# A change to a kernel

A Trainium2 kernel in raw Bass. Each change is traced through the code before it is run; then its result is given, and at the end why.

## The inputs

From the reference program:

~~~python
D_MODEL = 1024
BATCH = 1
SEQ = 256
DEPTH = 1
DEC_BATCH = 8
DEC_SEQ = 8
PAST_LEN = 2048
PAGE_SIZE = 128
MIX_WIDTH = D_MODEL
MOBA_HEADS = 8
MOBA_HEAD_DIM = 64
D_MOBA = MOBA_HEADS * MOBA_HEAD_DIM
MOBA_BLOCK = 256
MOBA_TOPK = 3
Q_BLOCK = 32
ROPE_THETA = 500000.0
ROPE_DIMS = MOBA_HEAD_DIM // 4
GLA_HEADS = 4
GLA_DK = 64
GLA_DV = 128
D_GLA_K = GLA_HEADS * GLA_DK
D_GLA = GLA_HEADS * GLA_DV
GLA_GATE_RANK = 16
GLA_GATE_NORM = 16.0
GLA_CHUNK = 64
D_FF = 2816
N_SUBLAYERS = 3
ALPHA = (2.0 * DEPTH) ** 0.25
BETA = (8.0 * DEPTH) ** -0.25
LN_EPS = 1e-5
RMS_EPS = 1e-6
MIX_COLS = (D_MOBA, D_MOBA, D_MOBA, D_GLA_K, D_GLA_K, D_GLA, D_GLA, GLA_GATE_RANK)
MIX_SPLITS = tuple(int(s) for s in np.cumsum(MIX_COLS)[:-1])
D_MIX_IN = int(sum(MIX_COLS))
kernel_name = 'hybrid_moba_gla_macaron_step'
_drawn_inputs = setup_inputs
def setup_inputs(seed: int = 0) -> dict:
    key = jax.random.key(seed)
    ks = jax.random.split(key, 21)
    n_pages = PAST_LEN // PAGE_SIZE
    n_phys = (DEC_BATCH * n_pages * 5) // 4
    def nrm(k, shape, scale):
        return jax.random.normal(k, shape, jnp.float32) * scale
    page_table = jax.random.permutation(ks[5], n_phys)[:DEC_BATCH * n_pages]
    page_table = page_table.reshape(DEC_BATCH, n_pages).astype(jnp.int32)
    return {
        'x_prompt': nrm(ks[0], (BATCH, SEQ, D_MODEL), 1.0),
        'x_sample': nrm(ks[1], (DEC_BATCH, DEC_SEQ, D_MODEL), 1.0),
        'cache_k': nrm(ks[2], (DEPTH, n_phys, PAGE_SIZE, MOBA_HEADS, MOBA_HEAD_DIM), 1.0),
        'cache_v': nrm(ks[3], (DEPTH, n_phys, PAGE_SIZE, MOBA_HEADS, MOBA_HEAD_DIM), 1.0),
        'state_gla': nrm(ks[4], (DEPTH, DEC_BATCH, GLA_HEADS, GLA_DK, GLA_DV), 1.0),
        'page_table': page_table,
        'c_prompt': nrm(ks[6], (BATCH, D_MODEL), 1.0),
        'c_sample': nrm(ks[7], (DEC_BATCH, D_MODEL), 1.0),
        'w_ada': nrm(ks[8], (DEPTH, D_MODEL, 3 * N_SUBLAYERS * D_MODEL), 0.5 * D_MODEL ** -0.5),
        'b_ada': nrm(ks[9], (DEPTH, 3 * N_SUBLAYERS * D_MODEL), 0.01),
        'ln_g': 1.0 + nrm(ks[10], (DEPTH, N_SUBLAYERS, D_MODEL), 0.01),
        'ln_b': nrm(ks[11], (DEPTH, N_SUBLAYERS, D_MODEL), 0.01),
        'w_ffn1_in': nrm(ks[12], (DEPTH, D_MODEL, 2 * D_FF), D_MODEL ** -0.5),
        'w_ffn1_out': nrm(ks[13], (DEPTH, D_FF, D_MODEL), BETA * D_FF ** -0.5),
        'w_mix_in': nrm(ks[14], (DEPTH, D_MODEL, D_MIX_IN), D_MODEL ** -0.5),
        'w_gk_up': nrm(ks[15], (DEPTH, GLA_GATE_RANK, D_GLA_K), GLA_GATE_RANK ** -0.5),
        'b_gk': nrm(ks[16], (DEPTH, D_GLA_K), 0.1),
        'gla_norm_g': 1.0 + nrm(ks[17], (DEPTH, GLA_DV), 0.01),
        'w_mix_out': nrm(ks[18], (DEPTH, MIX_WIDTH, D_MODEL), BETA * MIX_WIDTH ** -0.5),
        'w_ffn2_in': nrm(ks[19], (DEPTH, D_MODEL, 2 * D_FF), D_MODEL ** -0.5),
        'w_ffn2_out': nrm(ks[20], (DEPTH, D_FF, D_MODEL), BETA * D_FF ** -0.5),
    }
def setup_inputs(seed=0):
    import zlib
    import numpy as np
    out = dict(_drawn_inputs(seed))
    spreads = {}
    factors = {'ln_g': 3.106, 'gla_norm_g': 200.0, 'cache_v': 15.89, 'ln_b': 5.512, 'cache_k': 4.979}
    for name, (base, spread) in spreads.items():
        noise = np.random.default_rng([zlib.crc32(name.encode()), seed]).standard_normal(out[name].shape)
        drawn = base * np.exp(spread * noise) if base else spread * noise
        out[name] = __import__('jax').numpy.asarray(drawn.astype(out[name].dtype))
    for name, factor in factors.items():
        out[name] = (out[name] * factor).astype(out[name].dtype)
    return out
~~~

## The kernel

This version passes the check below. Parts that the changes do not touch are left out, as marked.

~~~python
from contextlib import ExitStack
import numpy as np
import concourse.bass as bass
from concourse import mybir
F32 = mybir.dt.float32
F32R = mybir.dt.float32r
I32 = mybir.dt.int32
ALU = mybir.AluOpType
ACT = mybir.ActivationFunctionType
X_AXIS = mybir.AxisListType.X
P = 128
D = 1024
KT = D // P
S = 256
NB, T = 8, 8
NS = NB * T
N = S + NS
TILES = [(0, P), (P, P), (S, NS)]
FF = 2816
FC = FF // P
H, HD = 8, 64
HP = H // 2
# ... lines 23 to 39 left out
NPAIR = NB // 2
# ... lines 41 to 47 left out
A1, F1, O1, A2, MI, MO, F2, O2, END = 0, 8, 52, 68, 74, 86, 90, 112, 128
MI_TILES = [0, 1, 2, 3, 6, 7, 4, 5, 8, 9, 10, 11]
EARLY_SLOT = (2, 1)
MO_BANKS = [0, 3, 5, 0]
READ = {"F1": 1, "O1": 23, "MI": 31, "MO": 43, "F2": 47, "O2": 69}
def landed_need(n):
    if MO <= n < MO + 2:
        return 32
    return 32 * sum(1 for m in range(n % R, n + 1, R) if not MO <= m < MO + 2)
# ... lines 57 to 114 left out
for _i in range(NPAIR):
    _m = 4 * _i + 3
    FILLS += point_fills(_m) + point_fills(_m + 1)
    if _i:
        PAGE_GROUPS += [("v", _i - 1, g, 1) for g in range(4)]
        FILLS += [("pick", _i - 1)]
    FILLS += [("p", _i, q) for q in range(5)]
    for _j in range(4):
        if _i + 1 < NPAIR:
# ... lines 124 to 127 left out
PAGE_GROUPS += [("v", NPAIR - 1, g, 1) for g in range(4)]
FILLS += [("pick", NPAIR - 1)]
# ... lines 130 to 135 left out
    queue, last, buf, before = [(MI + x) % R for x in range(R)] + [IN_H], {}, [], []
# ... lines 137 to 167 left out
def shape_constants():
    p = np.arange(P)
    parts = {}
    parts["ident"] = np.eye(P)
# ... lines 172 to 197 left out
    own = np.full((P, NPAIR, NS), NEG)
    for r in range(P):
        for i in range(NPAIR):
# ... lines 201 to 205 left out
    f = np.arange(HP * 2 * T)[None]
# ... lines 207 to 234 left out
def layer_kernel(nc, a, o):
    ctx = ExitStack()
    with ctx:
        def sb(name, shape, dt=F32, where=ctx):
            return where.enter_context(nc.sbuf_tensor(name, shape, dt))
        def sem(name):
            return ctx.enter_context(nc.semaphore(name))
# ... lines 242 to 250 left out
        kT = sb("kT", [P, 2, HP, 512])
# ... lines 252 to 258 left out
        Hh = sb("Hh", [P, KT, N], F32R)
        Hl = sb("Hl", [P, KT, N], F32R)
        mod = sb("mod", [P, NM * KT, NC])
        cpk = sb("cpk", [P, KT, 32])
        arow = sb("arow", [P, 2, 256])
# ... lines 264 to 275 left out
        Qz = sb("Qz", [P, NB, HP, 32])
        knew = sb("knew", [P, HP, NS])
# ... lines 278 to 289 left out
            M = sb("M", [P, NCH, N], F32, mixer)
            W = sb("W", [P, WORK], F32, mixer)
            small = sb("small", [P, 192], F32, mixer)
        B = [ctx.enter_context(nc.psum_tensor(f"B{i}", [P, 512], F32)) for i in range(8)]
        OB = 2
        low_mo = Gh[:, :, :].rearrange("p c n -> p (c n)")[:, SLOT:2 * SLOT]
        def split_view(t, n, kind):
            v = t[:, wbuf(n), :]
            if n == MO + 1 and t is wl:
                v = low_mo
            if kind == "ffn_in":
                return v.rearrange("p (a k f) -> p a k f", a=2, k=KT)
            if kind == "wide":
                return v.rearrange("p (k f) -> p k f", k=KT)
            if kind == "ffn_out":
                return v[:, 0:11 * P].rearrange("p (k f) -> p k f", k=11)
            raise ValueError(kind)
        def raw_view(n):
            if n == MO:
                return M[:, :, :].rearrange("p c n -> p (c n)")[:, 0:SLOT]
            return W[:, 0:SLOT] if n == MO + 1 else raw[:, n % R, :]
        def landing(n):
            return landed_mo[n - MO] if MO <= n < MO + 2 else landed[n % R]
        def page_at(b, j):
            if b == IN_H:
                half = (pages_h, pages_l)[j // 2][:, HP:KT, :].rearrange("p c n -> p (c n)")
                return half[:, 512 * (j % 2):512 * (j % 2) + 512]
            if b == IN_M:
                return M[:, :, :].rearrange("p c n -> p (c n)")[:, 512 * j:512 * j + 512]
            if b == IN_W:
                return W[:, 512 * j:512 * j + 512]
            return ring[:, 4 * b + j, :]
        def tb(key):
            return B[BANK[FILL_AT[key]]][:, :]
        taken = [0]
        def cut(w):
            taken[0] += w
            assert taken[0] <= WORK
            return W[:, taken[0] - w:taken[0]]
        vn = cut(3 * 512).rearrange("p (t f) -> p t f", t=3)
        att = cut(3 * 512).rearrange("p (t h i) -> p t h i", t=3, h=GH)
        vgn = cut(3 * 512).rearrange("p (t f) -> p t f", t=3)
        kn = cut(3 * 512).rearrange("p (t f) -> p t f", t=3)
        st = cut(NB * GP * GV).rearrange("p (b c v) -> p b c v", b=NB, c=GP)
        stp = cut(GP * GV).rearrange("p (c v) -> p c v", c=GP)
        bb = cut(2 * N).rearrange("p (c n) -> p c n", c=2)
        Zf = Z[:, :, :].rearrange("p k n -> p (k n)")
        pp = [Zf[:, 384 * i:384 * (i + 1)] for i in range(4)]
        ppT = [Zf[:, 384 * i:384 * (i + 1)] for i in (4, 5)]
        tD, tE, tQ, tK = [Zf[:, 640 * i:640 * (i + 1)].rearrange("p (c n) -> p c n", c=2) for i in range(4)]
        att01 = M[:, CV:CV + 4, :].rearrange("p c n -> p (c n)")[:, 0:512].rearrange("p (h i) -> p h i", h=GH)
        masked = st[:, :, :, :].rearrange("p b c v -> p (b c v)")[:, 0:1024].rearrange("p (t h i) -> p t h i", t=2, h=GH)
        kdn = kn[:, :, 0:256]
        kdm = kn[0:NS, 0:2, 256:512]
        gv = Zf[:, 0:4 * N]
        gtmp = M[:, CQG:CQG + 4, :].rearrange("p c n -> p (c n)")
        gsq = [sg[:, 0, :], hf[:, 0, :], sg[:, 1, :], hf[:, 1, :]]
        prob_own, PT_own, om = arow[:, 0, 0:P], arow[:, 0, P:2 * P], arow[:, 1, :]
        qgT, kgT, ggT = M[:, CQG:CQG + 2, :], M[:, CKG:CKG + 2, :], M[:, CGG:CGG + 4, :]
        eb = rstd[:, 0:2 * NS].rearrange("p (c n) -> p c n", c=2)
        gate, rank, bmax, nbias, sums = (small[:, 0:8], small[:, 8:16], small[:, 16:25], small[:, 25:34],
                                         small[:, 34:43])
        mneg, ssum, rinv = small[:, 43:44], small[:, 44:45], small[:, 45:46]
        wins, ties = [small[:, 64 + 64 * x:128 + 64 * x].rearrange("p (n m) -> p n m", n=NBLK) for x in range(2)]
        own_mask = C("own").rearrange("p (i s) -> p i s", i=NPAIR)
        tie_mask = C("tie").rearrange("p (n m) -> p n m", n=NBLK)
        gmask = C("gmask").rearrange("p (l i) -> p l i", l=5)
        landed = [sem(f"landed_{i}") for i in range(R)]
        landed_mo = [sem(f"landed_mo_{i}") for i in range(2)]
        page_landed = [sem(f"page_landed_{i}") for i in range(GROUPS + 3)]
        hi_ready, lo_ready = sem("hi_ready"), sem("lo_ready")
        used = sem("used")
        s_c, s_prm, s_x, s_cst = sem("c_landed"), sem("prm_landed"), sem("x_landed"), sem("cst_landed")
        s_early = sem("early_cst_landed")
        s_gla, s_pg = sem("gla_landed"), sem("pages_landed")
        act_step, dve_step, pool_step = sem("act_step"), sem("dve_step"), sem("pool_step")
        c_sig, c_silu, c_T, c_ready, c_zero = sem("c_sig"), sem("c_silu"), sem("c_T"), sem("c_ready"), sem("c_zero")
        prm_T, x_T, x_copied = sem("prm_T"), sem("x_T"), sem("x_copied")
        out_read = sem("out_read")
        ada_row, ada_comb = sem("ada_row"), sem("ada_comb")
        hs_ready, h_ready, hh_ready, hl_ready = sem("hs_ready"), sem("h_ready"), sem("hh_ready"), sem("hl_ready")
        sig_ready, g_ready = sem("sig_ready"), sem("g_ready")
        z_ready, zsum_ready = sem("z_ready"), sem("zsum_ready")
        mean_ready, d_ready, sq_ready, sq_used = sem("mean_ready"), sem("d_ready"), sem("sq_ready"), sem("sq_used")
        std_ready = sem("std_ready")
        rg_hi, rg_lo, mi_sig = sem("rg_hi"), sem("rg_lo"), sem("mi_sig")
        roped, mod_ready = sem("roped"), sem("mod_ready")
        new_ready = sem("new_ready")
        ps_max, ps_exp, ps_norm, po_hi = sem("ps_max"), sem("ps_exp"), sem("ps_norm"), sem("po_hi")
        g_abs, g_ln, g_D, g_e, g_qk = sem("g_abs"), sem("g_ln"), sem("g_D"), sem("g_e"), sem("g_qk")
        g_eb, kd_diff, g_kd, kd_ready, att_ready = (sem("g_eb"), sem("kd_diff"), sem("g_kd"), sem("kd_ready"),
                                                    sem("att_ready"))
        go_sq, go_r, go_o, go_hi, go_done = sem("go_sq"), sem("go_r"), sem("go_o"), sem("go_hi"), sem("go_done")
        x_scaled, x_final, rows_zero = sem("x_scaled"), sem("x_final"), sem("rows_zero")
        sp_half, km_ready = sem("sp_half"), sem("km_ready")
        q_zero, q_ready, pad_zero = sem("q_zero"), sem("q_ready"), sem("pad_zero")
# ... lines 386 to 391 stand in the diff
        Y_BANKS = [B[4], B[5], B[6], B[0], B[1], B[2]]
        Y_GROUPS = [(half, t) for half in range(2) for t in range(3)]
        Y_ON_ACT = (3, 5)
        def y_copies(n, act):
            return sum(1 for m in range(n + 1) if (m in Y_ON_ACT) == act)
        class Steps:
            def __init__(self, eng, s):
                self.eng, self.s, self.base, self.k = eng, s, 0, 0
            def __call__(self, ins):
                ins.then_inc(self.s, 1)
                self.k += 1
                self.eng.wait_ge(self.s, self.base + self.k)
        class At:
            def __init__(self, n0=0, i=0, step=0):
                self.n0, self.i = n0 + i * step, None
            def __call__(self, f, off=0):
                return f(self.n0 + off)
        def split_through(n):
            return parts_before(n + 1)
        block = ctx.enter_context(nc.Block())
        @block.sync
        def _(sp):
            ada = a["w_ada"].rearrange("(k p) f -> p k f", p=P)
            ffn_in = [a[w].rearrange("(k p) (h f) -> p k h f", p=P, h=2) for w in ("w_ffn1_in", "w_ffn2_in")]
            ffn_out = [a[w].rearrange("(k p) f -> p k f", p=P) for w in ("w_ffn1_out", "w_ffn2_out")]
            mix_in = a["w_mix_in"].rearrange("(k p) f -> p k f", p=P)
            mix_out = a["w_mix_out"].rearrange("(k p) f -> p k f", p=P)
            def wait_used(n):
                kind, i, g, bi = PAGE_GROUPS[n]
# ... lines 421 to 424 left out
            def wait_free(t):
                n = t.n0
                if n == MO:
                    wait_used(LAST_GROUP[IN_M])
                elif n == MO + 1:
                    wait_used(LAST_GROUP[IN_W])
                elif MO + 2 <= n < F2 + 2:
                    wait_used(LAST_GROUP[n % R])
                elif n >= R and is_ada(n - R):
                    sp.wait_ge(used, n - R + 1)
                elif n >= R:
                    sp.wait_ge(lo_ready, t(split_through, -R))
            def load_wide(t, src, c):
# ... lines 438 to 440 left out
                for ks in (slice(0, 4), slice(4, 8)):
# ... lines 442 to 464 left out
            def load_pages(n):
# ... lines 466 to 474 left out
                elif b == IN_H:
                    sp.wait_ge(used, MI + 12)
# ... lines 477 to 492 left out
            sp.dma_start(xn[0:NS, 2, :], a["x_sample"]).then_inc(s_x, 16)
# ... lines 494 to 513 left out
            for n in range(len(PAGE_GROUPS)):
                for k in range(2):
                    if n == len(PAGE_GROUPS) - 8 + 3 * k:
                        load_wide(At(MO + k), mix_out, 256 * k)
                load_pages(n)
            for k in range(2, 4):
                load_wide(At(MO + k), mix_out, 256 * k)
            for k in range(2):
                load_ffn_in(At(F2 + k), ffn_in[1], P * k)
            for i in range(5):
                for j in range(4):
                    load_ffn_in(At(F2 + 2 + j, i, 4), ffn_in[1], i * 512 + P * (2 + j))
# ... lines 526 to 528 left out
            for n, (half, t) in enumerate(Y_GROUPS):
# ... lines 530 to 534 left out
                fs = slice(512 * half, 512 * half + 512)
                dst = o["y_prompt"][t0:t0 + tn, fs] if t < 2 else o["y_sample"][:, fs]
                sp.dma_start(dst, xn[0:tn, t, fs]).then_inc(y_stored, 16)
# ... lines 538 to 540 left out
        def _(pe):
            ident = C("ident")
# ... lines 543 to 546 left out
            def product(out, t, high, low, xh, xl, start, stop, low_waited):
# ... lines 548 to 553 left out
                for k, w in enumerate(low):
                    m = pe.matmul(out, w, xh[k], start=False, stop=stop and k == last)
                return m
            def first_slot(t, kind, b0, s):
                vh, vl = split_view(wh, t.n0, kind), split_view(wl, t.n0, kind)
# ... lines 559 to 561 left out
                for h in range(2):
                    for k in range(KT):
# ... lines 564 to 566 left out
                        pe.matmul(B[b0 + h][:, 0:N], part(vh, h, k), Hh[:, k, :], start=(k == 0), stop=False)
                        pe.matmul(B[b0 + h][:, 0:N], part(vh, h, k), Hl[:, k, :], start=False, stop=False)
                wait_low(t)
                for h in range(2):
                    for k in range(KT):
                        m = pe.matmul(B[b0 + h][:, 0:N], part(vl, h, k), Hh[:, k, :], start=False, stop=(k == KT - 1))
                m.then_inc(used, 1)
            def pair_slot(t, kind, b0):
                vh, vl = split_view(wh, t.n0, kind), split_view(wl, t.n0, kind)
                wait_high(t)
                xh, xl = [Hh[:, k, :] for k in range(KT)], [Hl[:, k, :] for k in range(KT)]
                for h in range(2):
                    if kind == "ffn_in":
                        high, low = [vh[:, h, k, :] for k in range(KT)], [vl[:, h, k, :] for k in range(KT)]
                    else:
                        fs = slice(h * P, (h + 1) * P)
                        high, low = [vh[:, k, fs] for k in range(KT)], [vl[:, k, fs] for k in range(KT)]
                    m = product(B[b0 + h][:, 0:N], t, high, low, xh, xl, True, True, h == 1)
                m.then_inc(used, 1)
            def early_slot(k):
                t = At(MO + k)
                vh, vl = split_view(wh, t.n0, "wide"), split_view(wl, t.n0, "wide")
                parts = [(c, 0, N) for c in range(HP, KT)] + [(c, 0, S) for c in range(HP)]
                wait_high(t)
                for h in range(2):
                    for c, lo, hi in parts:
                        out, w = B[MO_BANKS[k] + h][:, lo:hi], vh[:, c, h * P:(h + 1) * P]
                        pe.matmul(out, w, Hh[:, c, lo:hi], start=(c == HP), stop=False)
                        pe.matmul(out, w, Hl[:, c, lo:hi], start=False, stop=False)
                wait_low(t)
                for h in range(2):
                    for c, lo, hi in parts:
                        pe.matmul(B[MO_BANKS[k] + h][:, lo:hi], vl[:, c, h * P:(h + 1) * P], Hh[:, c, lo:hi],
                                  start=False, stop=False)
# ... lines 601 to 613 stand in the diff
                ks = range(11 * half, 11 * half + 11)
                product(B[bank][:, 0:N], t, [vh[:, k, :] for k in range(11)], [vl[:, k, :] for k in range(11)],
                        [Gh[:, k, :] for k in ks], [Gl[:, k, :] for k in ks],
                        half == 0, half == 1, False).then_inc(used, 1)
            def ada_slot(n):
                pair, half = divmod(ADA_AT[n], 2)
                v = raw[:, n % R, :].rearrange("p (k f) -> p k f", k=4)
                if half == 0 and pair >= 2:
                    pe.wait_ge(ada_row, pair - 1)
                pe.wait_ge(landed[n % R], landed_need(n))
                for k in range(4):
                    m = pe.matmul(B[4 + pair % 2][32 * k:32 * k + 32, :], cpk[:, 4 * half + k, :], v[:, k, :],
                                  start=(half == 0), stop=(half == 1))
                m.then_inc(used, 1)
            def ada_turn(pair, bank, tile):
                pe.wait_ge(ada_row, pair + 1)
                for h in range(4):
                    col = NC * (tile + h)
                    m = pe.matmul(B[bank][:, col:col + NC], arow[:, h // 2, h % 2 * P:(h % 2 + 1) * P],
                                  C("comb"), start=True, stop=True)
                m.then_inc(ada_comb, 1)
            def hidden_out(base, read):
                for i in range(4):
                    for j in range(4):
                        if j % 2 == 0:
                            pe.wait_ge(out_read, i * 2 + (read + j // 2 - 1))
                        hidden_slot(At(base + j, i, 4), j % 2, j // 2)
            def keep_busy(bank, n):
                for _ in range(n):
                    pe.matmul(bank[:, :], ident, cst[:, 0:512], start=True, stop=True)
# ... lines 644 to 659 left out
            def x_tile(k):
# ... lines 661 to 664 left out
                for t, (t0, tn) in enumerate(TILES):
                    m = pe.transpose(B[(2 + k) % 4][:, t0:t0 + tn], xn[0:tn, t, k * P:(k + 1) * P],
                                     ident[0:tn, 0:tn])
# ... lines 668 to 670 left out
            for k in range(KT):
                m = pe.transpose(B[0][:, NC * k:NC * (k + 1)], crow[:, k * P:(k + 1) * P], ident[0:NC, 0:NC])
            m.then_inc(c_T, 1)
            pe.wait_ge(c_ready, 1)
            for k in range(8):
                ada_slot(A1 + k)
                if k == 4:
                    pe.wait_ge(s_prm, 16 * len(PRM_ROWS))
                    pe.transpose(B[1][:, 0:NPRM], prow[:, :], ident[0:NPRM, 0:NPRM]).then_inc(prm_T, 1)
# ... lines 680 to 714 left out
            def turn_bank(key):
# ... lines 716 to 721 left out
                return tb(key)
# ... lines 723 to 730 left out
            def turn_keys(i, j, bi):
                at = wait_pages(("k", i, j, bi))
                for p in range(4):
                    bank = turn_bank(("k", i, j, bi, p))
                    for c in range(HP):
                        m = pe.transpose(bank[:, c * P:(c + 1) * P], at[p][:, c * P:(c + 1) * P], ident)
                    m.then_inc(tp_filled, 1)
            def scores(i, j):
                if 4 * i + j >= 2:
                    pe.wait_ge(s_act, 4 * i + j - 1)
                for bi in range(2):
                    wait_act(("k", i, j, bi, 3))
                    wait_dve(("k", i, j, bi, 3))
                    for c in range(HP):
# ... lines 745 to 747 left out
            def own_scores(i):
                bank = turn_bank(("own", i))
                for bi in range(2):
                    for c in range(HP):
                        m = pe.matmul(bank[32 * c:32 * c + 32, 0:NS], Qz[:, 2 * i + bi, c, :], knew[:, c, :],
                                      start=(bi == 0), stop=(bi == 1))
                m.then_inc(tp_filled, 1)
            def turn_probs(i):
                for q in range(5):
                    bank = turn_bank(("p", i, q))
                    pe.wait_ge(exp_done, 9 * i + min(2 * q + 2, 9))
                    if q < 4:
                        for p in range(4):
                            at = (4 * q + p) * P
                            m = pe.transpose(bank[:, p * P:(p + 1) * P], prob[:, at:at + P], ident)
                    else:
                        m = pe.transpose(bank[:, 0:P], prob_own, ident)
                    m.then_inc(tp_filled, 1)
            def values(i, bi, g):
                out = B[OB][:, bi * P:(bi + 1) * P]
# ... lines 768 to 775 left out
                for p in range(4):
                    for c in range(HP):
# ... lines 778 to 780 left out
                if g == 3:
                    wait_dve(("p", i, 4))
                    for c in range(HP):
# ... lines 784 to 786 left out
            def pick_heads(i):
                bank = turn_bank(("pick", i))
                pe.wait_ge(om_ready, i + 1)
                for bi in range(2):
                    m = pe.matmul(bank[:, 0:HP * 2 * T], om[:, bi * P:(bi + 1) * P], C("sel"), start=(bi == 0),
                                  stop=(bi == 1))
                m.then_inc(tp_filled, 1)
            def prompt_scores(h):
                bank = turn_bank(("ps", h))
                rows = slice(HD * (h % 2), HD * (h % 2) + HD)
# ... lines 797 to 799 left out
            def turn_prompt(h):
                bank = turn_bank(("pt", h))
                pe.wait_ge(ps_norm, h + 1)
                for c in range(3):
                    m = pe.transpose(bank[:, c * P:(c + 1) * P], pp[h % 4][:, c * P:(c + 1) * P], ident)
                m.then_inc(tp_filled, 1)
            def prompt_values(c):
                bank = turn_bank(("po", c))
                wait_act(("pt", 2 * c + 1))
                for hh in range(2):
                    o_ = bank[HD * hh:HD * hh + HD, :]
                    vs, pT = slice((2 * c + hh) * HD, (2 * c + hh + 1) * HD), ppT[hh]
# ... lines 812 to 815 left out
            def level(lv):
# ... lines 817 to 819 left out
                for t in tiles:
                    t0 = TILES[t][0]
                    i0 = t0 if lv < 5 else P
                    for h in range(GH):
                        rows = slice(GK * (h % 2), GK * (h % 2) + GK)
# ... lines 825 to 829 left out
                if lv == 0:
                    banks = [turn_bank(("ga2", odd)) for odd in range(2)]
                    for h in range(GH):
                        rows = slice(GK * (h % 2), GK * (h % 2) + GK)
                        m = pe.matmul(banks[h % 2][0:NS, h // 2 * P:h // 2 * P + NS], tK[rows, h // 2, S:N],
# ... lines 835 to 837 left out
            def gla_out(h):
# ... lines 839 to 842 left out
                rows, c, vs = slice(GK * (h % 2), GK * (h % 2) + GK), h // 2, slice(h * GV, (h + 1) * GV)
# ... lines 844 to 846 left out
                pe.matmul(out[:, S:N], vgn[:, 2, vs], att[:, 2, h, 0:NS], start=True, stop=False)
                for b in range(NB):
                    bs = slice(S + T * b, S + T * (b + 1))
# ... lines 850 to 855 left out
            def turn_kd():
                bank = turn_bank(("kd", 0))
                pe.wait_ge(kd_ready, 1)
                for t in range(2):
                    for c in range(GP):
                        m = pe.transpose(bank[:, 256 * t + c * P:256 * t + (c + 1) * P],
                                         tK[:, c, t * P:(t + 1) * P], ident)
                m.then_inc(tp_filled, 1)
                bank = turn_bank(("kd", 1))
                for c in range(GP):
                    m = pe.transpose(bank[0:NS, c * P:(c + 1) * P], tK[:, c, S:N], ident)
                m.then_inc(tp_filled, 1)
            def state_prompt():
                bank = turn_bank(("sp",))
                wait_act(("kd", 0))
                for c in range(GP):
                    cs = slice(c * 256, (c + 1) * 256)
# ... lines 873 to 876 left out
            def state_sample(b):
                bank = turn_bank(("ss", b))
                pe.wait_ge(km_ready, b + 1)
                for c in range(GP):
                    cs = slice(c * 256, (c + 1) * 256)
                    m = pe.matmul(bank[:, cs], kdm[:, b % 2, c * P:(c + 1) * P], vgn[0:NS, 2, cs],
# ... lines 883 to 909 left out
            def gates():
# ... lines 911 to 913 left out
                for k in range(KT):
                    pe.matmul(rg[0:RANK, 0:N], wrgh[:, k, :], Hh[:, k, :], start=(k == 0), stop=False)
                    pe.matmul(rg[0:RANK, 0:N], wrgh[:, k, :], Hl[:, k, :], start=False, stop=False)
                    m = pe.matmul(rg[0:RANK, 0:N], wrgl[:, k, :], Hh[:, k, :], start=False, stop=(k == KT - 1))
# ... lines 918 to 928 left out
            def turn_back(name, base):
                for t, (t0, tn) in enumerate(TILES):
                    bank = turn_bank((name, t))
                    for x in range(4):
                        m = pe.transpose(bank[0:tn, x * P:(x + 1) * P], M[:, base + x, t0:t0 + tn], ident)
# ... lines 934 to 982 left out
            for i in range(NPAIR):
                m0 = 4 * i + 3
                point(m0)
                if i:
                    for g in range(4):
                        values(i - 1, 1, g)
                point(m0 + 1)
                if i:
                    pick_heads(i - 1)
                turn_probs(i)
                for j in range(4):
                    if i + 1 < NPAIR:
                        if j == 3:
                            own_scores(i + 1)
                        turn_keys(i + 1, j, 0)
                        turn_keys(i + 1, j, 1)
                    if i == NPAIR - 1 and j == EARLY_SLOT[0]:
                        pe.wait_ge(go_done, 1)
                        wait_dve(("po", HP - 1))
                        early_slot(0)
                    values(i, 0, j)
                    if i + 1 < NPAIR:
                        if j < 2:
                            point(m0 + 2 + j)
                        scores(i + 1, j)
            for g in range(4):
                if g == EARLY_SLOT[1]:
                    early_slot(1)
                values(NPAIR - 1, 1, g)
            pick_heads(NPAIR - 1)
# ... lines 1013 to 1018 stand in the diff
            norm_mean(1)
            norm_var(1)
            keep_busy(B[2], 12)
            pe.wait_ge(out_read, READ["F2"])
            first_slot(At(F2), "ffn_in", 0, 2)
            pair_slot(At(F2 + 1), "ffn_in", 2)
            for i in range(5):
                for j in range(4):
                    pe.wait_ge(out_read, i * 4 + (READ["F2"] + j + 1))
                    pair_slot(At(F2 + 2 + j, i, 4), "ffn_in", 2 * (j % 2))
            pe.wait_ge(g_ready, 2 * FC)
            hidden_out(O2, READ["O2"])
            norm_mean(2)
            norm_var(2)
            keep_busy(B[2], 6)
            for n, (half, t) in enumerate(Y_GROUPS):
                t0, tn = TILES[t]
                for k in range(4 * half, 4 * half + 4):
                    if t == 0:
                        pe.wait_ge(x_final, k + 1)
                    m = pe.transpose(Y_BANKS[n][0:tn, (k % 4) * P:(k % 4 + 1) * P], X[:, k, t0:t0 + tn], ident)
                m.then_inc(y_T, 1)
        @block.scalar
        def _(act):
            step = Steps(act, act_step)
            def act_(out, in_, func=ACT.Copy, **kw):
                return act.activation(out, in_, func, **kw)
            def high(t):
                n = t.n0
                act.wait_ge(landing(n), landed_need(n))
                if before_refill(n):
                    act.wait_ge(used, before_refill(n))
                act_(wh[:, wbuf(n), :], raw_view(n)).then_inc(hi_ready, 1)
            def round_input(s, lo=0, hi=KT):
                src = scaled if s else Z
                act.wait_ge(hs_ready, s + 1 + (1 if s or lo else 0))
                act_(Hh[:, lo:hi, S:N], src[:, lo:hi, S:N]).then_inc(hh_ready, 1)
                for k in range(lo, hi):
                    act.wait_ge(h_ready, KT * s + k + 1)
                    if s:
                        act_(Hh[:, k, 0:S], src[:, k, 0:S], ACT.Identity, bias=mod[:, 3 * s * KT + k, 0:1]
                             ).then_inc(hh_ready, 1)
                    else:
                        act_(Hh[:, k, 0:S], src[:, k, 0:S]).then_inc(hh_ready, 1)
# ... lines 1063 to 1079 left out
            def ada_rows(pair, last):
                act.wait_ge(used, last + 1)
                if pair >= 1:
                    act.wait_ge(ada_comb, pair)
                act_(arow[:, :, :].rearrange("p a f -> p (a f)"), B[4 + pair % 2][:, :]).then_inc(ada_row, 1)
# ... lines 1085 to 1097 left out
            for i in range(11):
                for j in range(2):
                    act.wait_ge(used, F1 + 4 * i + 2 * j + 1)
# ... lines 1101 to 1119 left out
            def keys_act(i, j, bi):
                for p in range(4):
                    key = ("k", i, j, bi, p)
                    if on_act(key):
# ... lines 1124 to 1126 left out
                        else:
                            act.wait_ge(used, MI + 12)
                        act_(kT[:, bi, :, p * P:(p + 1) * P], tb(key).rearrange("p (c s) -> p c s", c=HP)
# ... lines 1130 to 1135 left out
            def exps(i, lo, hi):
# ... lines 1137 to 1142 left out
                for n in range(lo, hi):
                    v = prob[:, BLK * n:BLK * (n + 1)] if n < NBLK else prob_own[:, 0:NS]
                    act_(v, v, ACT.Exp, scale=HD ** -0.5, bias=nbias[:, n:n + 1],
                         accum_out=sums[:, n:n + 1]).then_inc(exp_done, 1)
            def probs_act(i):
                for q in (2, 3):
# ... lines 1149 to 1151 left out
                    act_(PT[:, 4 * q:4 * q + 4, :], tb(("p", i, q)).rearrange("p (k s) -> p k s", k=4)
                         ).then_inc(tp_act, 1)
            def out_high(i):
                wait_fill(("pick", i))
                act_(Hh[:, 0:HP, S + 2 * T * i:S + 2 * T * (i + 1)],
                     tb(("pick", i))[:, 0:HP * 2 * T].rearrange("p (c s) -> p c s", c=HP)).then_inc(o_hi, 1)
# ... lines 1158 to 1163 left out
            def prompt_high(c):
                wait_fill(("po", c))
                act_(Hh[:, c, 0:S], tb(("po", c))[:, 0:S]).then_inc(po_hi, 1)
            def prompt_turned(h):
# ... lines 1168 to 1170 left out
                act_(ppT[h % 2], tb(("pt", h))[:, 0:3 * P]).then_inc(tp_act, 1)
# ... lines 1172 to 1179 left out
            def mix(k):
# ... lines 1181 to 1193 left out
                if k in (13, 14):
                    for h in (2 * (k - 13), 2 * (k - 13) + 1):
                        wait_fill(("go", h))
                        act_(gsq[h], tb(("go", h))[:, 0:N], ACT.Square).then_inc(go_sq, 1)
                if k == 14:
                    act.wait_ge(stored, 4 * 16)
                    wait_fill(("kd", 0))
                    act_(kdn[:, 0:2, :], tb(("kd", 0)).rearrange("p (t f) -> p t f", t=2)).then_inc(tp_act, 1)
                    wait_fill(("kd", 1))
                    act_(kdn[0:NS, 2, :], tb(("kd", 1))[0:NS, 0:256]).then_inc(tp_act, 1)
                if k == 15:
                    wait_fill(("sp",))
                    src = tb(("sp",)).rearrange("p (c h v) -> p c h v", c=GP, h=2)
# ... lines 1207 to 1212 left out
                if k == 18:
                    act.wait_ge(go_o, 1)
                    act.wait_ge(v_used, v_index(2, 0, 3) + 1)
                    act_(Hh[:, HP:KT, :].rearrange("p c n -> p (c n)"), gtmp).then_inc(go_hi, 1)
            def turned_back(name, dst):
                for t, (_, tn) in enumerate(TILES):
                    wait_fill((name, t))
                    if name == "nv" and t == 2:
                        act_(vnew[0:NS, :], tb((name, t))[0:NS, :]).then_inc(new_ready, 1)
                    act_(dst[0:tn, t, :], tb((name, t))[0:tn, :]).then_inc(tp_act, 1)
            for n in range(12):
                act.wait_ge(used, MI + n + 1)
# ... lines 1225 to 1233 left out
                if n == 0:
                    wait_fill(("rg",))
                    act_(hf[0:RANK, 0, :], tb(("rg",))[0:RANK, 0:N]).then_inc(tp_act, 1)
# ... lines 1237 to 1242 left out
                if n == 4:
                    act.wait_ge(roped, 4)
                    act.wait_ge(q_zero, 1)
                    for hh in range(2):
                        for bi in range(2):
                            rows = slice(HD * hh, HD * hh + HD)
                            act_(Qz[rows, :, :, :].rearrange("p (i two) c s -> p two i c s", two=2
                                                             )[:, bi, :, :, 16 * bi + T * hh:16 * bi + T * hh + T],
                                 M[rows, CQ:CQ + HP, S:N].rearrange("p c (i two t) -> p two i c t", two=2, t=T)[:, bi]
                                 ).then_inc(q_ready, 1)
                if n == 5:
                    act.wait_ge(roped, 8)
                    act_(knew[:, :, :], M[:, CK:CK + HP, S:N]).then_inc(new_ready, 1)
# ... lines 1256 to 1263 left out
            for odd in range(2):
                wait_fill(("ga", 5, odd))
                act_(att01.rearrange("p (h two) i -> p two h i", two=2)[:, odd],
                     tb(("ga", 5, odd))[:, 0:2 * P].rearrange("p (h i) -> p h i", h=GP)).then_inc(tp_act, 1)
# ... lines 1268 to 1288 left out
            for i in range(NPAIR):
# ... lines 1290 to 1296 left out
                if i + 1 < NPAIR:
# ... lines 1298 to 1303 left out
            act.wait_ge(s_out, 8 * NPAIR)
            high(At(MO))
            high(At(MO + 1))
            out_high(NPAIR - 1)
            for k in range(4):
                high(At(MO + k + 2))
# ... lines 1310 to 1312 left out
            for k in range(2):
                act.wait_ge(used, F2 + k + 1)
                act_(sg[:, k, :], B[2 * k][:, 0:N], ACT.Sigmoid).then_inc(sig_ready, 1)
                high(At(F2 + k + 2))
            for i in range(5):
                for j in range(4):
                    act.wait_ge(used, At(F2 + 2 + j, i, 4)(lambda m: m + 1))
                    act.wait_ge(out_read, i * 4 + (READ["F2"] + j + 1))
                    act_(sg[:, j % 2, :], B[2 * (j % 2)][:, 0:N], ACT.Sigmoid).then_inc(sig_ready, 1)
                    high(At(F2 + 4 + j, i, 4))
# ... lines 1323 to 1339 left out
        def _(dve):
# ... lines 1341 to 1343 left out
            def low(t):
                n = t.n0
                dve.wait_ge(hi_ready, t(split_through))
                if before_refill(n):
                    dve.wait_ge(used, before_refill(n))
                dst = low_mo if n == MO + 1 else wl[:, wbuf(n), :]
                dve.tensor_tensor(dst, raw_view(n), f32(wh[:, wbuf(n), :]), ALU.subtract
                                  ).then_inc(lo_ready, 1)
# ... lines 1352 to 1371 left out
            def modulate(s, lo=0, hi=KT):
# ... lines 1373 to 1375 left out
                if s:
                    r = rstd[:, S:N].unsqueeze(1).broadcast_to([P, KT, NS])
# ... lines 1378 to 1390 left out
                def rest(k):
                    dve.wait_ge(hh_ready, rounded(s, k))
                    hh = f32(Hh[:, k, 0:S])
                    if s:
                        m = dve.scalar_tensor_tensor(out=Hl[:, k, 0:S], in0=dst[:, k, 0:S],
                                                     scalar=mod[:, 3 * s * KT + k, 0:1], in1=hh, op0=ALU.add,
                                                     op1=ALU.subtract)
                    else:
                        m = dve.tensor_tensor(Hl[:, k, 0:S], dst[:, k, 0:S], hh, ALU.subtract)
# ... lines 1400 to 1404 left out
                dve.tensor_tensor(Hl[:, lo:hi, S:N], dst[:, lo:hi, S:N], f32(Hh[:, lo:hi, S:N]), ALU.subtract
# ... lines 1406 to 1469 left out
            low(At(F1))
            low(At(F1 + 2))
            for i in range(11):
                for j in range(2):
                    dve.wait_ge(sig_ready, i * 2 + (j + 1))
                    hidden(i * 2 + j, j, i * 2 + (READ["F1"] + j + 1))
                    low(At(F1 + 2 * j + 4 if 2 * i + j < 20 else O1 + j, i if 2 * i + j < 20 else 0, 4))
# ... lines 1477 to 1485 left out
            for i in range(4):
                for j in range(4):
                    if j % 2:
                        dve.wait_ge(used, At(O1 + j, i, 4)(lambda m: m + 1))
                        residual(i * 2 + j // 2, B[j // 2], 2, True, i * 2 + (READ["O1"] + j // 2 + 1))
                    if 4 * i + j < 14:
                        low(At(O1 + j + 2, i, 4))
            norm(0)
            modulate(1)
            low(At(MI))
            low(At(MI + 1))
# ... lines 1497 to 1506 left out
            def keys_dve(i, j, bi):
                for p in range(4):
                    key = ("k", i, j, bi, p)
                    if not on_act(key):
# ... lines 1511 to 1513 left out
                        dve.tensor_copy(kT[:, bi, :, p * P:(p + 1) * P], tb(key).rearrange("p (c s) -> p c s", c=HP)
# ... lines 1515 to 1521 left out
            def own(i):
                n = FILL_AT[("own", i)]
                wait_fill(("own", i))
                dst = prob_own[:, 0:NS]
                dve.tensor_tensor(dst, tb(("own", i))[:, 0:NS], own_mask[:, i, :], ALU.add).then_inc(tp_dve, 1)
# ... lines 1527 to 1552 left out
            def probs_dve(i, q):
# ... lines 1554 to 1556 left out
                if q < 4:
                    dst, src = PT[:, 4 * q:4 * q + 4, :], tb(("p", i, q)).rearrange("p (k s) -> p k s", k=4)
                else:
                    dst, src = PT_own, tb(("p", i, q))[:, 0:P]
                dve.tensor_copy(dst, src).then_inc(tp_dve, 1)
            def own_heads(i):
                dve.wait_ge(pv_out, 2 * i + 2)
                dve.wait_ge(rinv_ready, i + 1)
                if i >= 1:
                    wait_fill(("pick", i - 1))
                dve.scalar_tensor_tensor(out=om, in0=B[OB][:, 0:256], scalar=rinv, in1=C("diag"), op0=ALU.mult,
                                         op1=ALU.mult).then_inc(om_ready, 1)
            def out_low(i):
                dve.wait_ge(o_hi, i + 1)
                ts = slice(S + 2 * T * i, S + 2 * T * (i + 1))
                dve.tensor_tensor(Hl[:, 0:HP, ts], tb(("pick", i))[:, 0:HP * 2 * T].rearrange("p (c s) -> p c s", c=HP),
                                  f32(Hh[:, 0:HP, ts]), ALU.subtract).then_inc(tp_dve, 1)
            def prompt_max(h):
# ... lines 1575 to 1579 left out
                dve.tensor_tensor(pr, tb(("ps", h))[:, 0:3 * P], C("causal"), ALU.add).then_inc(tp_dve, 1)
# ... lines 1581 to 1592 left out
            def prompt_low(c):
                dve.wait_ge(po_hi, c + 1)
                dve.tensor_tensor(Hl[:, c, 0:S], tb(("po", c))[:, 0:S], f32(Hh[:, c, 0:S]), ALU.subtract
# ... lines 1596 to 1622 left out
            def level_masks(lv):
                mk = gmask[:, lv, :].unsqueeze(1).unsqueeze(1).broadcast_to([P, 2, GP, P])
                dst = att[:, 0:2, :, :]
                for odd in range(2):
                    n = FILL_AT[("ga", lv, odd)]
                    wait_fill(("ga", lv, odd))
                    src = tb(("ga", lv, odd)).rearrange("p (t h i) -> p t h i", t=2, h=GP)
# ... lines 1630 to 1632 left out
                if lv == 0:
                    mk = gmask[0:NS, 0, 0:NS].unsqueeze(1).broadcast_to([NS, GP, NS])
                    for odd in range(2):
                        wait_fill(("ga2", odd))
                        src = tb(("ga2", odd))[0:NS, 0:2 * P].rearrange("p (h i) -> p h i", h=GP)[:, :, 0:NS]
                        to = att[0:NS, 2, :, 0:NS].rearrange("p (h two) i -> p two h i", two=2)[:, odd]
# ... lines 1639 to 1644 left out
            def gla_scaled(h):
# ... lines 1646 to 1648 left out
                dve.scalar_tensor_tensor(out=gtmp[:, N * h:N * (h + 1)], in0=tb(("go", h))[:, 0:N],
                                         scalar=prmT[:, ng:ng + 1], in1=ggT[:, h, :], op0=ALU.mult, op1=ALU.mult
                                         ).then_inc(tp_dve, 1)
            def gla_var(h):
                wait_fill(("gm", h))
                dve.tensor_scalar(gv[:, N * h:N * (h + 1)], tb(("gm", h))[:, 0:N], RMS_EPS, None, ALU.add
                                  ).then_inc(tp_dve, 1)
            def own_rows(b):
                bm = C("bmask", NS)
                if b >= 2:
                    wait_fill(("ss", b - 2))
                dve.tensor_scalar(kdm[:, b % 2, :], kdn[0:NS, 2, :], bm[:, b:b + 1], None, ALU.mult
                                  ).then_inc(km_ready, 1)
            def state_new(b):
                wait_fill(("ss", b))
                src = tb(("ss", b)).rearrange("p (c h v) -> p c h v", c=GP, h=2)
                for h in range(2):
                    rows = slice(GK * h, GK * h + GK)
# ... lines 1667 to 1671 left out
            def mix(k):
# ... lines 1673 to 1713 left out
                if k == 19:
                    dve.wait_ge(go_hi, 1)
                    dve.tensor_tensor(Hl[:, HP:KT, :].rearrange("p c n -> p (c n)"), gtmp,
                                      f32(Hh[:, HP:KT, :]).rearrange("p c n -> p (c n)"), ALU.subtract
                                      ).then_inc(go_done, 1)
            b_gk = PRM_AT["b_gk"]
            def gates_in():
                for c in range(GP):
                    wait_fill(("z", c))
                    dve.tensor_scalar(tD[:, c, :], tb(("z", c))[:, 0:N], prmT[:, b_gk + c:b_gk + c + 1], None, ALU.add
# ... lines 1724 to 1727 left out
            def rope(c):
                wait_fill(("rot", c))
                dve.tensor_tensor(hf[:, 1, :], tb(("rot", c))[:, 0:N], C("sin"), ALU.mult).then_inc(tp_dve, 1)
# ... lines 1731 to 1740 left out
            for n in range(12):
# ... lines 1742 to 1748 left out
                if n < 10:
                    low(At(MI + n + 2))
# ... lines 1751 to 1787 left out
            keys_dve(0, 3, 0)
            keys_dve(0, 3, 1)
            point(2)
            for i in range(NPAIR):
                m0 = 4 * i + 3
                block_values(i, 3)
                choose(i)
                point(m0)
                if i:
                    own_heads(i - 1)
                point(m0 + 1)
                if i:
                    out_low(i - 1)
                probs_dve(i, 0)
                probs_dve(i, 1)
                totals(i)
                probs_dve(i, 4)
                if i + 1 < NPAIR:
                    for j in range(4):
                        if j == 3:
                            own(i + 1)
                        keys_dve(i + 1, j, 0)
                        keys_dve(i + 1, j, 1)
                        if j < 2:
                            point(m0 + 2 + j)
                        if j < 3:
                            block_values(i + 1, j)
            low(At(MO))
            low(At(MO + 1))
# ... lines 1817 to 1828 stand in the diff
                dve.wait_ge(sig_ready, FC + k + 1)
                hidden(k, k, READ["F2"] + k + 1)
                low(At(F2 + k + 2))
            for i in range(5):
                for j in range(4):
                    dve.wait_ge(sig_ready, i * 4 + (FC + 3 + j))
                    hidden(i * 4 + (2 + j), j % 2, i * 4 + (READ["F2"] + 3 + j))
                    low(At(F2 + 4 + j, i, 4))
                    if i < 2:
                        stream(1, 4 * i + j)
            for i in range(3):
                for j in range(4):
                    if j % 2:
                        dve.wait_ge(used, At(O2 + j, i, 4)(lambda m: m + 1))
                        residual(i * 2 + j // 2, B[j // 2], 8, True, i * 2 + (READ["O2"] + j // 2 + 1))
                    low(At(O2 + j + 2, i, 4))
            low(At(O2 + 14))
            dve.wait_ge(used, O2 + 14)
            residual(6, B[0], 8, True, READ["O2"] + 7)
            low(At(O2 + 15))
            dve.wait_ge(used, O2 + 16)
            residual(7, B[1], 8, True, READ["O2"] + 8)
            norm(2)
            for k in range(KT):
                g = PRM_AT["ln_g"] + 2 * KT + k
                dve.scalar_tensor_tensor(out=X[:, k, :], in0=Z[:, k, :], scalar=prmT[:, g:g + 1], in1=rstd[:, :],
                                         op0=ALU.mult, op1=ALU.mult).then_inc(x_scaled, 1)
            for n, (half, t) in enumerate(Y_GROUPS):
                if n not in Y_ON_ACT:
# ... lines 1858 to 1861 left out
        def _(pool):
# ... lines 1863 to 1867 left out
            pool.memset(vnew[NS:P, :], 0.0).then_inc(pad_zero, 1)
# ... lines 1869 to 1883 left out
            step(pool.memset(vgn[NS:P, 2, :], 0.0))
            pool.memset(att[NS:P, 2, :, :], 0.0).then_inc(rows_zero, 1)
            pool.wait_ge(rows_zero, 1)
            pool.wait_ge(ada_comb, 18)
            pool.memset(prob_own[:, NS:P], 0.0).then_inc(pad_zero, 1)
# ... lines 1889 to 1891 left out
            pool.dma_start(o["k_sample"], kn[0:NS, 2, :]).then_inc(stored, 16)
            pool.wait_ge(tp_act, act_through(FILL_AT[("nv", 2)]))
            pool.dma_start(o["v_prompt"].rearrange("(t p) f -> p t f", p=P), vn[:, 0:2, :]).then_inc(stored, 16)
            pool.dma_start(o["v_sample"], vn[0:NS, 2, :]).then_inc(stored, 16)
# ... lines 1896 to 1903 left out
_OUTS = {
    "y_prompt": ((S, D), (1, S, D)), "y_sample": ((NS, D), (NB, T, D)),
    "k_prompt": ((S, H * HD), (1, 1, S, H, HD)), "v_prompt": ((S, H * HD), (1, 1, S, H, HD)),
    "gla_prompt": ((GH, GK, GV), (1, 1, GH, GK, GV)),
    "k_sample": ((NS, H * HD), (1, NB, T, H, HD)), "v_sample": ((NS, H * HD), (1, NB, T, H, HD)),
    "gla_sample": ((NB * GH, GK, GV), (1, NB, GH, GK, GV)),
}
_SHAPES = {
    "x_prompt": (S, D), "x_sample": (NS, D), "cache_k": (NPHYS, PAGE, H * HD), "cache_v": (NPHYS, PAGE, H * HD),
# ... lines 1913 to 1933 left out
~~~

## The check

Each version is built for the chip and then run in the instruction-level simulator with its race detector on. The run must end, and the outputs must be finite and agree with the reference within bounds. A version can fail by a data race, a semaphore race, a deadlock, NaN or inf, wrong values, a read of memory that it has not written, or a refusal by the build. The simulator fills memory that was never written with NaN and refuses most reads of bytes that still belong to an earlier tile. The race detector takes semaphore waits and drains, with what follows from them, as order. Queue order serves between TensorE's matmuls and transposes, except in the row-tile case below; on another engine it does not order a compute instruction's write after an earlier compute instruction's read, whatever the distance. It also counts as data races, when nothing orders them, two engines on one PSUM bank and 32-partition quadrant, reads included; two matmuls from different row tiles of one tiling mode into one bank and quadrant; and two Pool instructions in which different Q7 cores both read or both write the same 16 partitions, the cores being counted from each operand's start partition. A wait on an engine's compute instruction covers its earlier compute instructions. Most reads of SBUF or PSUM bytes last written under another tensor's name are refused, padding included.

## Change 1, to the kernel above

~~~diff
--- before.py
+++ after.py
@@ -386,6 +386,7 @@
         tp_filled, tp_act, tp_dve = sem("tp_filled"), sem("tp_act"), sem("tp_dve")
         s_out, own_ready, bias_ready, exp_done = sem("s_out"), sem("own_ready"), sem("bias_ready"), sem("exp_done")
         rinv_ready, v_used, pv_out, om_ready = sem("rinv_ready"), sem("v_used"), sem("pv_out"), sem("om_ready")
+        late_copied, mo_whole = sem("late_copied"), sem("mo_whole")
         o_hi, s_act, s_dve = sem("o_hi"), sem("s_act"), sem("s_dve")
         y_T, y_act, y_dve, y_stored, stored = sem("y_T"), sem("y_act"), sem("y_dve"), sem("y_stored"), sem("stored")
         MEAN, VAR = B[7][:, 0:N], B[3][:, 0:N]
@@ -601,13 +602,18 @@
             def late_slot(k):
                 t = At(MO + k)
                 vh, vl = split_view(wh, t.n0, "wide"), split_view(wl, t.n0, "wide")
+                out = B[OB][0:NS, 256 * k:256 * k + 256]
+                for c in range(HP):
+                    pe.matmul(out, Hh[:, c, S:N], vh[:, c, :], start=(c == 0), stop=False)
+                    pe.matmul(out, Hl[:, c, S:N], vh[:, c, :], start=False, stop=False)
+                    m = pe.matmul(out, Hh[:, c, S:N], vl[:, c, :], start=False, stop=(c == HP - 1))
+                m.then_inc(used, 1)
+            def turn_late(k):
+                pe.wait_ge(late_copied, k + 1)
                 for h in range(2):
-                    out, fs = B[MO_BANKS[k] + h][:, S:N], slice(h * P, (h + 1) * P)
-                    for c in range(HP):
-                        pe.matmul(out, vh[:, c, fs], Hh[:, c, S:N], start=False, stop=False)
-                        pe.matmul(out, vh[:, c, fs], Hl[:, c, S:N], start=False, stop=False)
-                        m = pe.matmul(out, vl[:, c, fs], Hh[:, c, S:N], start=False, stop=(c == HP - 1))
-                m.then_inc(used, 1)
+                    m = pe.matmul(B[MO_BANKS[k] + h][:, S:N], arow[0:NS, k, h * P:(h + 1) * P], ident[0:NS, 0:NS],
+                                  start=False, stop=True)
+                m.then_inc(mo_whole, 1)
             def hidden_slot(t, half, bank):
                 vh, vl = split_view(wh, t.n0, "ffn_out"), split_view(wl, t.n0, "ffn_out")
                 wait_high(t)
@@ -1013,6 +1019,8 @@
             wait_dve(("pick", NPAIR - 1))
             late_slot(0)
             late_slot(1)
+            turn_late(0)
+            turn_late(1)
             pair_slot(At(MO + 2), "wide", MO_BANKS[2])
             pe.wait_ge(out_read, READ["MO"] + 1)
             pair_slot(At(MO + 3), "wide", MO_BANKS[3])
@@ -1817,12 +1825,21 @@
             own_heads(NPAIR - 1)
             out_low(NPAIR - 1)
             dve.wait_ge(stored, STORED_MIX * 16)
+            for k in range(2):
+                dve.wait_ge(used, MO + k + 1)
+                dve.tensor_copy(arow[0:NS, k, :], B[OB][0:NS, 256 * k:256 * k + 256]).then_inc(late_copied, 1)
+            low(At(MO + 2))
             for k in range(4):
-                dve.wait_ge(used, MO + k + 1)
+                if k < 2:
+                    dve.wait_ge(mo_whole, k + 1)
+                else:
+                    dve.wait_ge(used, MO + k + 1)
                 residual(2 * k, B[MO_BANKS[k]], 5, False, None)
                 residual(2 * k + 1, B[MO_BANKS[k] + 1], 5, True, READ["MO"] + k + 1)
-                if k < 3:
-                    low(At(MO + k + 2))
+                if k == 0:
+                    low(At(MO + 3))
+                if k == 2:
+                    low(At(F2))
             norm(1, lambda: low(At(F2 + 1)))
             modulate(2)
             for k in range(2):
~~~

### Trace

1. The diff, in order.
 - Semaphores: adds `late_copied` and `mo_whole`.
 - PE `late_slot(k)`: the output moves from `B[MO_BANKS[k] + h][:, S:N]` to `B[OB][0:NS, 256k:256k+256]`, with OB = 2. `Hh`/`Hl` sample columns become the stationary operand, and `vh`/`vl` `[:, c, :]` (256 wide) the moving one. One `used` increment stays.
 - PE `turn_late(k)`, new: waits `late_copied`, multiplies `arow[0:NS, k, ...]` with `ident[0:NS, 0:NS]` into `B[MO_BANKS[k] + h][:, S:N]` with `start=False`, and increments `mo_whole`.
 - PE order: late 0, late 1, turn 0, turn 1, then `pair_slot(MO + 2)`.
 - DVE: two copies from B[2] to `arow`, `low(MO+2)` placed after them, residuals k = 0, 1 gated on `mo_whole`, and `low(MO+3)` and `low(F2)` moved inside the loop.

2. Semaphore counts. `used` reaches MO+1 = 87 with `late_slot(0)` and 88 with `late_slot(1)`, since `early_slot` prints no increment. DVE waits 87, copies, and raises `late_copied` to 1; it waits 88, copies, and raises it to 2. PE waits 1 and 2 in `turn_late`, and raises `mo_whole` to 1 and 2. Each new semaphore has one incrementing engine and rising targets, so no wait can be met by a foreign increment.

3. Is there a cycle? `late_slot(0)` and `late_slot(1)` wait on neither new semaphore, so both copies can run. `turn_late` then proceeds. DVE does `low(At(MO + 2))`, which waits for `hi_ready`. ACT's `high` for k = 0 to 3 of `high(At(MO + k + 2))` may wait on `used` through `before_refill`, whose body is left out. `pair_slot(MO + 2)` needs that low part, which precedes every residual. `pair_slot(MO + 3)` needs `out_read` 44, given by the residuals of k = 0, and `low(MO+3)` comes straight after them. `low(F2)` comes after k = 2, which waited for `used >= 89`. These printed edges form no cycle.

4. Shapes. In `late_slot`, the stationary is [128, 64] and the moving [128, 256], so the output is [64, 256]. That is 1 KiB per partition, within one 2 KiB bank, for k = 0 at columns 0..255 and k = 1 at 256..511. In `turn_late`, the stationary is [64, 128] and the moving [64, 64], so the output is [128, 64], matching `[:, S:N]` with N = 320. The contraction starts at partition 0 on both sides. The operands are legal in size.

5. Are the values right? `late_slot` gives token by feature; a product with identity, stationary transposed, gives feature by token. `early_slot` writes columns 0..N for c = 4..7 first, with `start=(c == HP)`, and 0..S for c = 0..3. So columns S:N of banks 0, 1, 3 and 4 hold the c = 4..7 sum with bits set, and `start=False` adds the remaining four chunks. Feature slice `h * P` matches the old slice. The sum is complete.

6. Accumulation bits in bank 2. `late_slot(1)` begins with `start=(c == 0)`, which clears the bits of the entire bank over quadrants 0 and 1, the columns of k = 0 included. Does that spoil k = 0? Its group ended with its last matmul, and, as the PSUM page of the Trainium skill says, only bits are cleared and not data. Nothing is added to columns 0..255 afterwards, so their values stand.

7. Earlier users of bank 2. `own_heads(3)` reads `B[OB][:, 0:256]` on DVE. PE does `wait_dve(("pick", NPAIR - 1))` before `late_slot(0)`, and that is the `tp_dve` increment of `out_low(3)`, later on DVE than `own_heads(3)`. A wait on a compute instruction covers its engine's earlier compute instructions, so this read is closed.

8. Who else holds `arow`? After the ada rows, it carries `prob_own`, `PT_own` and `om`. Their last PE readers are `turn_probs(3)`, `values(3, ...)` and `pick_heads(3)`, all before `late_slot(0)` on PE. DVE's `wait_ge(used, MO + 1)` covers them. DVE's own write of `om` is covered through PE's wait on `om_ready`. ACT's exponentials into `prob_own` preceded PE's wait on `exp_done`. The copies write rows 0..63 before `turn_late` reads exactly rows 0..63. This closes.

9. Bank 2 between the two new users. PE issues, back to back:
 - `late_slot(0)`: 12 matmuls to `B[2][0:64, 0:256]`, `used` to 87;
 - `late_slot(1)`: 12 matmuls to `B[2][0:64, 256:512]`, `used` to 88.
 DVE issues `dve.wait_ge(used, MO + 1)`, that is 87, then `dve.tensor_copy(arow[0:NS, 0, :], B[OB][0:NS, 0:256])`. Does anything keep `late_slot(1)` out while that copy reads? Its new body has no wait at all, and its caller puts `late_slot(1)` directly after `late_slot(0)`. The first wait on `late_copied` stands in `turn_late(0)`, after all of `late_slot(1)`. In the other direction, the copy waits only for 87, not 88. `dve.wait_ge(stored, STORED_MIX * 16)` stands before the copy and concerns output stores, not these matmuls.

10. Do the disjoint columns help? Both accesses lie in bank 2, partitions 0..63, quadrants 0 and 1. The PSUM page of the Trainium skill gives the hazard by bank and quadrant, a TensorE write against a VectorE read at disjoint columns included, with wrong data on collision. The check likewise counts two engines on one bank and quadrant as a data race. TensorE queue order serves only PE against PE. The pair copy(k = 0) and `late_slot(1)` is therefore unordered. The old code put k = 0 in banks 0 and 1 and k = 1 in banks 3 and 4, so reading k = 0 early was harmless there.

11. The second copy waits for 88, after all writes to bank 2. `keep_busy(B[2], 12)` comes after `turn_late(1)`'s wait for `late_copied` 2, so that reuse is ordered.

12. Residual gates. k = 0 reads banks 0 and 1 after `mo_whole` 1, while `turn_late(1)` writes banks 3 and 4; k = 1 reads those after `mo_whole` 2. `pair_slot(MO + 2)` uses banks 5 and 6, and `pair_slot(MO + 3)` returns to 0 and 1 only after `out_read` 44. No conflict is found here.

13. Weighing. Counts, values, shapes and `arow` lifetimes close. One fault stands: DVE's first copy out of bank 2 is released by `used` = 87, exactly when PE goes on into `late_slot(1)` in the same bank and quadrants, and no wait lies between them in either direction. Since DVE can be held back by `stored`, actual overlap depends on timing, but a detector of missing order reports it anyway. The forecast is a data race in the form of a PSUM bank conflict.

Verdict before the run: it fails with a data race (chance of passing: 5 in 100).

### Result

The version failed with a data race.

~~~text
PsumBankConflict: PSUM bank conflict (core 0): DVE READ(B2) and the earlier PE WRITE(B2) both use PSUM bank 2, partitions 0-31, and nothing orders them: the earlier instruction is PE instruction #4105 and engine DVE is only synchronized with PE instructions through #4093.
Prior Instruction I-7241 :  PE Matmult out=[dt.float32@B2_set+256:[[512, 64], [1, 256]]] in=[dt.float32r@Gh_set+2816:[[7040, 128], [1, 256]], dt.float32r@Hh_set+1216:[[2560, 128], [1, 64]]] start_tensor_calc=False stop_tensor_calc=True tile_size=(128, 64) tile_position=(0, 0)  update:S[used]++1
Current Instruction I-11594 : DVE TensorCopy wait:S[used]>=87 out=[dt.float32@arow_set:[[512, 64], [1, 256]]] in=[dt.float32@B2_set:[[512, 64], [1, 256]]]  update:S[late_copied]++1
~~~

## Trying a fix

Step 9 found this. Prior I-7241, PE #4105, is the last of `late_slot(1)`'s 12 matmuls (`B2_set+256`); current I-11594 is the k = 0 copy, whose `used` >= 87 reaches only #4093. Both copies must wait for 88, the end of all writes to bank 2.

~~~diff
--- before.py
+++ after.py
@@ -1827,5 +1827,5 @@
             dve.wait_ge(stored, STORED_MIX * 16)
             for k in range(2):
-                dve.wait_ge(used, MO + k + 1)
+                dve.wait_ge(used, MO + 2)
                 dve.tensor_copy(arow[0:NS, k, :], B[OB][0:NS, 256 * k:256 * k + 256]).then_inc(late_copied, 1)
             low(At(MO + 2))
~~~

With 88 awaited, both copies follow every `late_slot` write, and `late_copied` 2 keeps `keep_busy(B[2], 12)` behind both reads. `late_slot(1)` needs neither copy, so the later wait closes no cycle, and no count or space changes. The remaining risk is a fault hidden behind the first one: `arow`'s earlier users in left-out lines, or the 64-row `turn_late` matmuls adding into banks that `early_slot` filled. Both look ordered, so a pass is likely. Chance of passing: 88 in 100.

The patched version passed the check.

The pass confirms that the late products, turned through `arow`, give values within the check's bounds, and the check found no further fault. The patched version was not run on a chip. The patch cures the fault: the first copy can no longer run beside `late_slot(1)` in bank 2. "Both copies must wait for 88" is too strong: the first could keep 87 if `late_slot(1)` waited for `late_copied` 1. Nor is 88 the end of all writes to bank 2: it ends the `late_slot` writes, and `keep_busy(B[2], 12)` writes the bank later.

## Why change 1 failed

The deciding rule is that two engines may not use one PSUM bank and quadrant unordered, even at disjoint columns. The check and the PSUM page of the Trainium skill both give it.

Before the change, k = 0 lay in banks 0 and 1 and k = 1 in banks 3 and 4, so a read released by 87 met no write of `late_slot(1)`, and the later `pair_slot(MO + 3)` in banks 0 and 1 waited for `out_read` 44.

By that page, an overlap on a chip raises `PSUM_COLLISION` and mostly spoils the read. Whether the two overlap in time there was not run.

The trace in hindsight. Step 9 decided it, and step 10 rightly added that disjoint columns do not help. One detail of step 1 is false, without effect on the verdict: `low(MO+3)` and `low(F2)` were not moved into the loop. The old loop already ran `low(At(MO + k + 2))` for k < 3. `low(MO+3)` moved from k = 1 to k = 0, and `low(F2)`, which is `low(MO+4)`, stayed at k = 2. Step 3's refill waits rest on left-out lines (`before_refill`). The patched version keeps the shared bank, the semaphores, `turn_late` and the residual gates, so its pass agrees with steps 3 to 8, 11 and 12 in the simulator. That includes step 6: clearing the bits of the whole bank leaves the values of k = 0 in place.

To carry over. When matmul outputs that had separate PSUM banks are packed into columns of one bank, check that every read of the first part by another engine is ordered against all writes to that bank and quadrant, not just against those to its own columns.
